# A change to a kernel

A Trainium2 kernel in raw Bass. Each change is traced through the code before it is run; then its result is given, and at the end why.

## The inputs

From the reference program:

~~~python
D_MODEL = 1024
BATCH = 1
SEQ = 256
DEPTH = 1
GRID_W = 64
CTX_LEN = 256
D_MIX = D_MODEL
CONV_CH = D_MIX // 2
CONV_WIDTH = 31
N_HEADS = 8
HEAD_DIM = (D_MIX - CONV_CH) // N_HEADS
ATTN_W = N_HEADS * HEAD_DIM
NA_ROWS = 8
NA_COLS = 16
QB_W = 16
KB_W = 32
N_EXPERTS = 16
D_EXPERT = 2048
EC_FACTOR = 2
N_MOD = 6
EPS = 1e-6
NEG_INF = -1e30
W_IN_COLS = 2 * CONV_CH + 3 * ATTN_W
DEPTH_2 = 2
CHUNK = 64
Q_BLOCK = 128
N_A_LAYERS = DEPTH_2 // 2
N_B_LAYERS = DEPTH_2 - N_A_LAYERS
NEG = -1e30
A_HEADS = 16
A_HEAD_DIM = D_MODEL // A_HEADS
IDX_HEADS = 8
IDX_DIM = 64
TOPK_MAX = 256
A_IN_COLS = A_HEADS * A_HEAD_DIM + 2 * A_HEAD_DIM + IDX_HEADS * IDX_DIM + IDX_DIM + IDX_HEADS
N_BUCKETS = 32
MAX_DISTANCE = 128
B_HEADS = 16
QK_NOPE = 64
QK_ROPE = 32
QK_DIM = QK_NOPE + QK_ROPE
V_DIM = 64
KV_LORA = 256
Q_LORA = 384
ROPE_THETA = 10000.0
D_FF = 4 * D_MODEL
_drawn_inputs = setup_inputs
def setup_inputs(seed=0):
    out = dict(first_inputs(seed))
    for name, value in second_inputs(seed + 1).items():
        if name != "x":
            out[name + "_2"] = value
    return out
def setup_inputs(seed=0):
    import zlib
    import numpy as np
    out = dict(_drawn_inputs(seed))
    spreads = {}
    factors = {'norm_mix_g': 3.491,
     'conv_b': 2.843,
     'conv_ln_g': 3.9,
     'conv_ln_b': 3.824,
     'rpb': 5.154,
     'norm_ffn_g': 2.805,
     'a_q_norm_2': 8.0,
     'a_k_norm_2': 8.0,
     'kv_norm_2': 8.0,
     'kv_lora_norm_2': 8.0,
     'k_norm_2': 8.0,
     'b_attn_norm_2': 8.0,
     'b_q_lora_norm_2': 8.0,
     'b_q_norm_2': 8.0}
    for name, (base, spread) in spreads.items():
        noise = np.random.default_rng([zlib.crc32(name.encode()), seed]).standard_normal(out[name].shape)
        drawn = base * np.exp(spread * noise) if base else spread * noise
        out[name] = jnp.asarray(drawn.astype(out[name].dtype))
    for name, factor in factors.items():
        out[name] = (out[name] * factor).astype(out[name].dtype)
    return out
~~~

## The kernel

This version passes the check below. Parts that the changes do not touch are left out, as marked.

~~~python
from contextlib import ExitStack
import numpy as np
import concourse.bass as bass
from concourse import mybir
F32 = mybir.dt.float32
F32R = mybir.dt.float32r
ALU = mybir.AluOpType
ACT = mybir.ActivationFunctionType
AX = mybir.AxisListType.X
P = 128
T = 256
NT = T // P
D = 1024
KD = D // P
# ... lines 15 to 17 left out
GRID_W = 64
CONV_CH = 512
TAPS = 31
PAD = TAPS // 2
NA_HEADS = 8
NA_ROWS, NA_COLS = 8, 16
HD = 64
RPB_R, RPB_C = 2 * NA_ROWS - 1, 2 * NA_COLS - 1
# ... lines 26 to 28 left out
CAP = 2 * T // N_EXP
# ... lines 30 to 37 left out
QK_NOPE, QK_ROPE, QK_DIM = 64, 32, 96
# ... lines 39 to 46 left out
C_ID, C_TRI, C_ONE, C_IOTA, C_COL, C_COS, C_SIN, C_REV, C_CHR, C_END = (
# ... lines 48 to 50 left out
V_CB, V_LG, V_LB, V_KVL, V_QL, V_AQ, V_AK, V_KN, V_QN, V_END = 72, 76, 80, 84, 86, 89, 90, 91, 92, 93
# ... lines 52 to 83 left out
class Banks:
    def __init__(self, full, free, chunk_used):
        self.full, self.free, self.chunk_used = full, free, chunk_used
        self.fills, self.signals, self.at, self.last, self.marks = [0] * 8, [0] * 8, {}, 7, {}
    def add(self, name, chunk=None, among=range(8)):
# ... lines 89 to 91 left out
        self.last = b
# ... lines 93 to 99 left out
    def filled(self, name):
        b, _, n, chunk = self.at[name]
        return (self.full[b], n) if chunk is None else (self.chunk_used, chunk + 1)
    def fill_sem(self, name):
        return self.full[self.at[name][0]]
    def drain_sem(self, name):
        return self.free[self.at[name][0]]
    def wait_free(self, eng, name):
        b, n, _, _ = self.at[name]
        if n:
            eng.wait_ge(self.free[b], n)
    def wait_all_free(self, eng, mark, among=range(8)):
# ... lines 112 to 116 left out
        self.eng, self.sem, self.n, self.turn = eng, sem, 0, 0
# ... lines 118 to 125 left out
def two_blocks(nc, I, out, rel_scratch):
    ctx = ExitStack()
    with ctx:
        def sb(name, shape, dtype=F32, scope=ctx):
            return scope.enter_context(nc.sbuf_tensor(name, shape, dtype))
        sems = {}
        def sem(name):
            if name not in sems:
                sems[name] = ctx.enter_context(nc.semaphore(name))
            return sems[name]
        REGIONS = {"ring": [SLOTS, SLOT], "xn": [NT, D], "feat": [4096], "big": [6144], "mid": [4096], "low": [4096],
                   "prob": [2048]}
        with ExitStack() as overlay:
            ring, xn, feat, big, mid, low, prob = (sb(n, [P] + w, scope=overlay) for n, w in REGIONS.items())
# ... lines 140 to 168 left out
        ident, tri, ones, reverse, chkmask_r = (con[:, c:c + P] for c in (C_ID, C_TRI, C_ONE, C_REV, C_CHR))
        iota, colmask = con[:, C_IOTA:C_IOTA + CAP], con[:, C_COL:C_COL + GRID_W]
        eps, warm = stat(1), stat(1)
        ctxt = cut(low, 0, NT, D)
        sg = cut(low, 2048, 4, T)
        acc = cut(low, 3072, 4, T)
        ytm = cut(low, 2048, NT, CONV_CH)
        g1bc, g2y = cut(low, 0, D), low[:, 1024:1536]
        mixT = cut(feat, 0, KD, T)
        bias = cut(big, 0, NT, NA_HEADS, T)
# ... lines 179 to 181 left out
        modrow = [prob[:, 0:512], big[:, 4608:5120], big[:, 4096:4608]]
        brow2 = big[:, 5632:6144]
        bias_row = [brow[:, 0, :], brow[:, 1, :], brow2]
        xnf = xn[:, :, :].rearrange("p t d -> p (t d)")
        qT1 = cut(xnf, 0, 4, T)
# ... lines 187 to 193 stand in the diff
        sgx, xsT, hid, hidT = low[:, 1536:2048], cut(low, 2048, KD, CAP), low[:, 2304:2816], cut(low, 2816, 4, P)
        S4, gst, ysb = low[:, 3328:3584], cut(low, 3584, NT, 4, CAP), prob[:, 1024:1536]
        affT, work16 = low[0:N_EXP, 3840:4096], prob[0:N_EXP, 1536:1792]
        hA = cut(prob, 0, KD, T)
# ... lines 198 to 228 left out
        def chunk(src):
# ... lines 230 to 234 left out
        proj = {}
# ... lines 236 to 306 left out
        chunk_used = sem("chunk_used")
        banks = Banks([sem(f"bank_full{b}") for b in range(8)], [sem(f"bank_free{b}") for b in range(8)], chunk_used)
        def group(*names, chunk=None, among=range(8)):
            for i, name in enumerate(names):
                banks.add(name, chunk if i == len(names) - 1 else None, among)
# ... lines 312 to 315 left out
        lower = range(4)
        group("a0", "a1", chunk=proj["a"], among=lower)
        group(*(f"cT{i}" for i in range(4)), among=range(4, 8))
        group("g0", among=lower)
        group("g1", chunk=proj["g"], among=lower)
        group("mod1", among=[6], chunk=mods[1, 3])
# ... lines 322 to 346 stand in the diff
                group(f"{name}0{n}")
            for n in range(2):
                group(f"{name}1{n}", chunk=cs[n])
        out_groups("wo", wo1)
        banks.mark("sums")
        group(*(f"x2T{i}" for i in range(4)), "lg", "ab2", "affT", "mkT", "pos", among=range(4))
        banks.mark("experts")
        group(*(f"hT{i}" for i in range(4)), among=range(6))
# ... lines 355 to 361 left out
        group("qiT0", "qiT1", "wi", "kiT", "kT", "ix0", "ix1", "ix2", "ix3", "ix4", "ix5",
              among=[b for b in unscored if b != held_back])
# ... lines 364 to 366 left out
        def pair_groups(pre, beside={}):
# ... lines 368 to 408 left out
        in_parts += ["ckvT", "dqT0", "dqT1"] + [f"m1T{i}" for i in range(4)]
        pool_split = [pa_c[3]] + wo2 + [first_mlp[0]] + wo3 + [first_mlp[1]]
        def high_no(n):
# ... lines 412 to 425 stand in the diff
        def bk(name):
            return bank[banks.bank(name)]
        GATE, UP, MISC, TURN = bank[0], bank[1], bank[2], bank[3]
# ... lines 429 to 432 left out
        norms = {n: tuple(stat(NT) for _ in range(3)) for n in ("rx", "rc", "r2", "rf", "ra", "rm0", "rb", "rm1", "rkv", "rq", "rkr")}
        half_ss = stat(NT * 2).rearrange("p (t d) -> p t d", t=NT)
        ra_eps = stat(NT)
        ln_st, ln_mv, ln_sd, ln_r = stat(2 * 6), stat(2 * 2), stat(2), stat(2)
# ... lines 437 to 441 left out
        at_m, at_s, at_r = (stat(8).rearrange("p (b h) -> p b h", b=4) for _ in range(3))
# ... lines 443 to 445 left out
        def _(sp):
            def stream(n, src, reuse=0, turn=0):
                if last_user(n, slot(n)):
                    sp.wait_ge(chunk_used, last_user(n, slot(n)) + turn)
                sp.dma_start(held_as(n, src), src).then_inc(slot_full[slot(n)], 16)
            sp.dma_start(ident, I["constants"][:, C_ID:C_ID + P]).then_inc(sem("ld_ident"), 16)
            sp.dma_start(x[:, :, :], I["x"][0].rearrange("(t p) d -> p t d", p=P)).then_inc(sem("ld_x"), 16)
# ... lines 453 to 456 left out
            sp.wait_ge(chunk_used, last_user(n, slot(n)))
            sp.dma_start(a_rows[0], chunks[n][:, 0:4, :]).then_inc(sem("a_first"), 16)
            stream(mods[0, 3], chunks[mods[0, 3]])
            sp.dma_start(a_rows[1], chunks[n][:, 4:8, :]).then_inc(slot_full[slot(n)], 16)
            sp.dma_start(ctxt, I["ctx"][0].rearrange("(t p) d -> p t d", p=P)).then_inc(sem("ld_ctx"), 16)
            sp.dma_start(con[:, C_TRI:C_END], I["constants"][:, C_TRI:C_END]).then_inc(sem("ld_con"), 16)
            for n in range(proj["a"] + 1, FIRST_EXP):
                stream(n, chunks[n])
            def expert_src(e, i):
                if i < 8:
                    w = I["w_gate" if i < 4 else "w_up"][0, e, 2 * P * (i % 4):2 * P * (i % 4 + 1), :]
                else:
                    w = I["w_down"][0, e, 4 * P * (i - 8):4 * P * (i - 7), :]
# ... lines 470 to 476 stand in the diff
            for i in range(PER_EXP):
                stream(FIRST_EXP + PER_EXP + i, expert_src(1, i))
            with sp.Fori(2, N_EXP) as e:
# ... lines 480 to 495 left out
            for t in range(NT):
                sp.wait_ge(sem("x_out"), t + 1)
                sp.dma_start(out[0, t * P:(t + 1) * P, :], x[:, t, :]).then_inc(sem("st_out"), 16)
            sp.wait_ge(sem("st_out"), 16 * NT)
        @block.gpsimd
        def _(pool):
# ... lines 502 to 506 left out
            def weights_low(n):
                width = width_of(n)
                pool.wait_ge(sem("w_high"), split_no(n) + 1)
# ... lines 510 to 522 stand in the diff
            low_a, raw_a, high_a = a_parts(1)
# ... lines 524 to 535 stand in the diff
            pool.wait_ge(sem("xf"), 2 * NT)
            pool.wait_ge(sem("rel_saved"), 16)
            pool.dma_start(strips, bass.AP(rel_scratch.tensor, 0, [[1, P], [REL, HEADS], [1, 384]]))\
                .then_inc(sem("ld_strips"), 16)
            pool.memset(low[:, 3072:3840], 0.0).then_inc(sem("pad_cleared"), 1)
# ... lines 541 to 564 left out
            def split_both(n):
# ... lines 566 to 568 left out
                pool.wait_ge(chunk_used, last_user(n, high_slot(n)))
                for part in range(8):
                    cs = slice(width * part, width * (part + 1))
                    pool.tensor_copy(high(n, 8 * width)[:, cs], loaded(n, 8 * width)[:, cs]).then_inc(sem("w_high_pool"), 1)
                    pool.wait_ge(sem("w_high_pool"), 8 * wo3.index(n) + part + 1)
# ... lines 574 to 576 left out
            for rows, at, after in ((kT3, C_MK, dq_c), (qT3, C_MQ, uq_c[1])):
                pool.wait_ge(chunk_used, after + 1)
# ... lines 579 to 584 left out
        def _(act):
# ... lines 586 to 614 left out
            def rms(name, src, junk, width, ready=None, tiles=range(NT)):
                ss, rs, _ = norms[name]
# ... lines 617 to 628 left out
            act.wait_ge(sem("eps"), 1)
# ... lines 630 to 650 left out
            def inputs_high(who, name):
                for i in range(4):
# ... lines 653 to 655 left out
                    for k in (2 * i, 2 * i + 1):
                        last = act.activation(hx[who][0][:, k, :], bk(f"{name}{i}")[:, (k % 2) * T:(k % 2 + 1) * T], ACT.Identity,
                                              bias=mvec(0, who, k), scale=A1[:, who, k:k + 1])
# ... lines 659 to 663 left out
            for half in range(2):
                act.wait_ge(*(loads(proj["a"]) if half else (sem("a_first"), 16)))
# ... lines 666 to 674 left out
            for dst, src in ((kn_bc, I["k_norm_2"].rearrange("(a d) -> a d", a=1)), (qn_bc, I["b_q_norm_2"])):
                act.dma_start(dst[:, :], src[:, QK_NOPE:].to_broadcast([P, QK_ROPE])).then_inc(sem("ld_kn"), 16)
# ... lines 677 to 682 left out
            weights_high(proj["k"])
            for i in range(2):
                act.wait_ge(*banks.filled(f"q{i}"))
                act.activation(qT1[:, 2 * i:2 * i + 2, :].rearrange("p a (t b) -> p (a t) b", t=NT)[:, :, ::-1],
                               bk(f"q{i}")[:, :].rearrange("p (a b) -> p a b", a=4), ACT.Copy, scale=HD ** -0.5).then_inc(banks.drain_sem(f"q{i}"), 1)
# ... lines 688 to 725 stand in the diff
                    act.wait_ge(sem(pre + "_max"), i + 1)
                    for h in range(heads):
                        last = act.activation(pexp[i % 3][:, h * n:(h + 1) * n], bk(f"{pre}S{i}")[:, h * n:(h + 1) * n],
                                              ACT.Exp, bias=at_m[:, i % 4, h:h + 1], scale=scale(i, h) if scale else 1.0,
                                              accum_out=at_s[:, i % 4, h:h + 1])
                    last.then_inc(banks.drain_sem(f"{pre}S{i}"), 1)
                def high_out(j):
                    rows, tokens = pair_rows(j)
                    act.wait_ge(*banks.filled(f"{pre}X{j}"))
                    act.activation(parts_out[0][:, rows, tokens],
                                   bk(f"{pre}X{j}")[:, 0:T].rearrange("p (a b) -> p a b", a=2), ACT.Copy).then_inc(sem(pre + "_hi"), 1)
                exp(0)
                for i in range(N_AT):
                    if i + 1 < N_AT:
                        exp(i + 1)
                    n = tile_step(i)[1] * 2 // P
                    act.wait_ge(*banks.filled(f"{pre}T{i}"))
                    act.activation(pT[i % 4][:, 0:n, :], bk(f"{pre}T{i}")[:, 0:n * P].rearrange("p (a b) -> p a b", a=n),
                                   ACT.Copy).then_inc(banks.drain_sem(f"{pre}T{i}"), 1)
                    if i >= 3 and i % 2:
                        high_out((i - 3) // 2)
# ... lines 747 to 757 stand in the diff
                    last = act.activation(mixT[:, m, :], bk(f"yT{i}")[:, (m % 2) * T:(m % 2 + 1) * T], ACT.Silu,
                                          bias=vT[:, V_LB + m:V_LB + m + 1], scale=vT[:, V_LG + m:V_LG + m + 1])
                last.then_inc(banks.drain_sem(f"yT{i}"), 1)
            def parts_high(name, dst, n=4, v=None):
                for i in range(n):
                    act.wait_ge(*banks.filled(f"{name}{i}"))
                    if v is None:
                        last = act.activation(dst[0][:, 2 * i:2 * i + 2, :],
# ... lines 766 to 771 left out
            def mlp_units(layer):
                n0 = 2 * N_FC * layer
                def units(c, turn=0):
                    for half in range(2):
                        if half == 0:
                            act.wait_ge(sem("ml_up"), turn + (N_FC * layer + c + 1))
                        else:
                            act.wait_ge(chunk_used, 2 * turn + (mlp_chunk(layer, c, False) + 1))
# ... lines 780 to 795 left out
            for i in (1, 3):
                act.wait_ge(*banks.filled(f"x2T{i}"))
                for k in (2 * i, 2 * i + 1):
                    last = act.activation(hA[:, k, :], bk(f"x2T{i}")[:, (k % 2) * T:(k % 2 + 1) * T], ACT.Identity,
                                          bias=B2[:, k:k + 1], scale=A2[:, k:k + 1])
                last.then_inc(banks.drain_sem(f"x2T{i}"), 1)
            act.wait_ge(sem("lg_max"), 1)
            for t in range(NT):
                last = act.activation(aff[:, t, :], bk("lg")[:, t * N_EXP:(t + 1) * N_EXP], ACT.Exp, bias=lg_m[:, t:t + 1],
                                      accum_out=lg_s[:, t:t + 1])
# ... lines 806 to 810 left out
            ss, rs, _ = norms["rf"]
            for t in range(NT):
                act.wait_ge(sem("ex_sum"), NT * (N_EXP - 1) + t + 1)
                for d in range(2):
                    act.activation(xn[:, t, 512 * d:512 * d + 512], SUM[2 * t + d][:, :], ACT.Square,
                                   accum_out=half_ss[:, t, d:d + 1]).then_inc(sem("rf_halves"), 1)
            for t in range(NT):
                act.wait_ge(sem("xf"), 2 * t + 2)
                z_ss, z_root, _ = norms["ra"]
# ... lines 820 to 905 left out
            for t in range(NT):
                last = act.activation(cut(prob, 1300, NT, QK_ROPE)[:, t, :], ckr[:, t, KV_LORA:], ACT.Square,
                                      accum_out=ss_kr[:, t:t + 1])
# ... lines 909 to 927 left out
            def query_latents(half, tiles):
                for t in tiles:
                    for m in range(2):
                        g, h = f"uq{t}{2 * half + m}", 8 * half + 4 * m
                        src = bk(g)[:, 0:4 * QK_DIM].rearrange("p (a b) -> p a b", a=4)
# ... lines 933 to 964 left out
        def _(pe):
# ... lines 966 to 970 left out
            def end(ins, name):
                ins.then_inc(chunk_used if banks.at[name][3] is not None else banks.fill_sem(name), 1)
# ... lines 973 to 1017 left out
            def mod_products(r, kp):
                n = mods[r, kp]
                need(n)
                if kp == 0:
                    banks.wait_free(pe, f"mod{r}")
                for kk in range(2):
                    k = 2 * kp + kk
                    for j in range(4):
                        last = pe.matmul(bk(f"mod{r}")[32 * j:32 * j + 32, :], sc[:, k, :],
                                         held(n, 2)[:, kk, 512 * j:512 * j + 512], start=(k == 0), stop=(k == KD - 1))
                used(last)
# ... lines 1029 to 1052 left out
            def feature_major(name, n, inputs):
# ... lines 1054 to 1056 left out
                for i, (m, h) in enumerate(tiles):
# ... lines 1058 to 1060 left out
                    for k in range(KD):
# ... lines 1062 to 1066 left out
                            if k % 2 == 0:
                                pe.wait_ge(*drained(f"xT{k // 2}"))
                        last = split_product(bk(g)[:, (i % 2) * T:(i % 2 + 1) * T],
                                             [w[:, k, m * P:(m + 1) * P] for w in split_as(n, KD, 512)],
# ... lines 1071 to 1076 stand in the diff
                if name != "v":
                    feature_major(name, proj[name], hx if name == "k" else hx[0:1])
# ... lines 1079 to 1084 stand in the diff
                elif name != "v":
                    mod_products(1, "gqkv".index(name))
            def mod_broadcast(i):
                n = (4, 5, 10, 11)[i]
                j = n % 4
# ... lines 1090 to 1129 stand in the diff
                    scores(i)
                def turn_out(j):
                    rows, tokens = pair_rows(j)
                    t = j // 4
                    pe.wait_ge(*drained(f"{pre}O{8 * t + rows.stop - 1}"))
# ... lines 1135 to 1141 left out
                for i in range(N_AT + 2):
                    if i + 2 < N_AT:
                        score_group(i + 2)
                    if i < N_AT:
                        n = tile_step(i)[1]
                        pe.wait_ge(*drained(f"{pre}S{i}"))
# ... lines 1148 to 1151 left out
                    if 0 < i <= N_AT:
                        pe.wait_ge(*drained(f"{pre}T{i - 1}"))
                        banks.wait_free(pe, f"{pre}O{i - 1}")
                        nb = tile_step(i - 1)[0] + 1
                        for h in range(2):
                            for b in range(nb):
                                last = pe.matmul(bk(f"{pre}O{i - 1}")[:, HD * h:HD * (h + 1)], pT[(i - 1) % 4][:, h * nb + b, :],
                                                 outputs(i - 1, h, b), start=(b == 0), stop=(b == nb - 1))
                        end(last, f"{pre}O{i - 1}")
                    if i >= 3 and i % 2:
                        turn_out((i - 3) // 2)
# ... lines 1163 to 1200 stand in the diff
                if ks[0] == 0:
                    pe.wait_ge(*drained("yT1"))
                for t in range(NT):
# ... lines 1204 to 1341 left out
            for g in range(6):
                t, n, heads = index_group(g)
# ... lines 1344 to 1348 left out
            def sa_scores(i):
                t, n, _ = tile_step(i)
# ... lines 1351 to 1483 left out
            def la_scores(i):
                t, n, _ = tile_step(i)
# ... lines 1486 to 1500 left out
        def _(dve):
            link = Link(dve, sem("dve_order"))
            def split(ap, a):
                return ap.rearrange("p (a b) -> p a b", a=a)
            def normed(name, dst, src, width, t):
                _, rs, rr = norms[name]
# ... lines 1507 to 1536 left out
            dve.memset(eps, EPS).then_inc(sem("eps"), 1)
# ... lines 1538 to 1550 left out
            def mod_row(r):
                dve.wait_ge(*banks.filled(f"mod{r}"))
                dve.wait_ge(sem("ld_brow"), 64)
                dve.tensor_tensor(modrow[r], bk(f"mod{r}")[:, :], bias_row[r], ALU.add)\
                    .then_inc(banks.drain_sem(f"mod{r}"), 1)
            def mod_columns(r):
                dve.wait_ge(*banks.filled(f"modT{r}"))
                src = bk(f"modT{r}")[:, :].rearrange("p (c j g) -> p c j g", c=4, j=4)[:, :, :, 0:2]
                dve.tensor_copy(modT[:, r, :, :, :], src).then_inc(banks.drain_sem(f"modT{r}"), 1)
# ... lines 1560 to 1608 left out
            def conv(i):
# ... lines 1610 to 1612 left out
                def tap(b, j, out):
                    m = 2 * i + b
                    dve.wait_ge(sem("conv_tap"), n0 + 2 * j + (b - 1))
                    dve.scalar_tensor_tensor(out=out, in0=vpad[:, m, bass.ds(j, T)], scalar=cw[:, m, bass.ds(j, 1)],
                                             in1=run[b], op0=ALU.mult, op1=ALU.add).then_inc(sem("conv_tap"), 1)
                for b in range(2):
                    m = 2 * i + b
                    dve.tensor_scalar(run[b], vpad[:, m, 0:T], cw[:, m, 0:1], vT[:, V_CB + m:V_CB + m + 1],
                                      ALU.mult, ALU.add).then_inc(sem("conv_tap"), 1)
# ... lines 1622 to 1630 left out
            dve.wait_ge(sem("conv_tap"), 4 * TAPS)
            def broadcast_row(i):
                dve.wait_ge(*banks.filled(f"bc{i}"))
                rows = slice(0, P) if i < 2 else slice(64 * (i - 2), 64 * (i - 1))
                dst = g1bc[:, 512 * i:512 * (i + 1)] if i < 2 else g2y[rows, :]
                dve.tensor_copy(dst, bk(f"bc{i}")[rows, :]).then_inc(banks.drain_sem(f"bc{i}"), 1)
            def conv_moments():
                for t in range(NT):
                    dve.wait_ge(*banks.filled(f"yc{t}"))
                    last = dve.bn_stats(ln_st[:, 6 * t:6 * t + 6], bk(f"yc{t}")[:, :])
                link(last)
                for t in range(NT):
                    last = dve.bn_aggr(ln_mv[:, 2 * t:2 * t + 2], ln_st[:, 6 * t:6 * t + 6])
                last.then_inc(sem("ln_var"), 1)
            def conv_normed():
                dve.wait_ge(sem("ln_sd"), 1)
                link(dve.reciprocal(ln_r, ln_sd))
                for t in range(NT):
# ... lines 1649 to 1691 stand in the diff
                    s = split(bk(f"{pre}S{i}")[:, 0:2 * n], 2)
                    dve.wait_ge(*banks.filled(f"{pre}S{i}"))
                    if add_biases:
                        add_biases(i, s)
                    last = dve.tensor_reduce(at_m[:, i % 4, :], s, AX, ALU.max, negate=True)
                    if scales:
                        link(last)
                        last = dve.tensor_tensor(at_m[:, i % 4, :], at_m[:, i % 4, :], scales(i), ALU.mult)
                    last.then_inc(sem(pre + "_max"), 1)
                def output(i):
                    dve.wait_ge(*drained(f"{pre}S{i}"))
                    link(dve.reciprocal(at_r[:, i % 4, :], at_s[:, i % 4, :]))
                    dve.wait_ge(*banks.filled(f"{pre}O{i}"))
                    first = HD * head_at(i, 0)
                    dve.tensor_tensor(split(token_out[:, i // 8, first:first + 2 * HD], 2), split(bk(f"{pre}O{i}")[:, 0:2 * HD], 2),
                                      at_r[:, i % 4, :].unsqueeze(2).to_broadcast([P, 2, HD]), ALU.mult)                        .then_inc(banks.drain_sem(f"{pre}O{i}"), 1)
                def low_out(j):
                    rows, tokens = pair_rows(j)
                    dve.wait_ge(sem(pre + "_hi"), j + 1)
# ... lines 1711 to 1714 left out
                for i in range(N_AT):
                    if i + 1 < N_AT:
                        maxima(i + 1)
                    if i:
                        output(i - 1)
                    if i >= 4 and i % 2 == 0:
                        low_out((i - 4) // 2)
                    if between:
                        between(i)
# ... lines 1724 to 1749 stand in the diff
                dve.wait_ge(*drained(name))
            scale_vector(A2[:, :], 4, 0, V_FFN)
            for j in range(2):
# ... lines 1753 to 1776 left out
            dve.tensor_reduce(lg_m, split(bk("lg")[:, 0:NT * N_EXP], NT), AX, ALU.max, negate=True).then_inc(sem("lg_max"), 1)
            dve.wait_ge(*drained("lg"))
            link(dve.reciprocal(lg_r, lg_s))
            dve.tensor_tensor(aff, aff, lg_r.unsqueeze(2).to_broadcast([P, NT, N_EXP]), ALU.mult).then_inc(sem("aff"), 1)
# ... lines 1781 to 1787 left out
            def take_largest(values, rest, m8, rounds):
                for r in rounds:
                    src = rest if r else values
# ... lines 1791 to 1905 left out
            def index_sum(g):
                t, n, heads = index_group(g)
# ... lines 1908 to 1949 left out
            def sa_bias(i, s):
                t, n, _ = tile_step(i)
# ... lines 1952 to 1964 left out
            def gained_low(n, gain, ks):
                if ks[0] == 0:
                    dve.wait_ge(sem("w_high"), high_no(n) + 1)
                w, hi, lo = held_as(n, chunks[n]), *split_as(n, KD, width_of(n) // KD)
# ... lines 1969 to 1973 left out
            def mlp(layer, done, norm=None):
                parts_low(f"m{layer}T", hA2, v=V_MLP + KD * layer)
                def units(c, blocks=0):
                    for half in range(2):
                        dve.wait_ge(sem("ml_relu"), 2 * blocks + (2 * N_FC * layer + 2 * c + half + 1))
                        r = relu_sb[half]
                        hi, lo = (u[:, 2 * half:2 * half + 2, :].rearrange("p a b -> p (a b)") for u in uT[c % 3])
# ... lines 1981 to 2090 left out
            def query_turn(part):
                if part:
                    dve.wait_ge(sem("q3"), 1)
                qr = Q3[:, :, hn * part:hn * part + hn, QK_NOPE:]
# ... lines 2095 to 2148 left out
~~~

## The check

Each version is built for the chip and then run in the instruction-level simulator with its race detector on. The run must end, and the outputs must be finite and agree with the reference within bounds. A version can fail by a data race, a semaphore race, a deadlock, NaN or inf, wrong values, a read of memory that it has not written, or a refusal by the build. The simulator fills memory that was never written with NaN and refuses most reads of bytes that still belong to an earlier tile.

## Change 1, to the kernel above

~~~diff
--- before.py
+++ after.py
@@ -187,7 +187,11 @@
         kT1 = cut(mid, 0, 4, 512)
         v1 = cut(mid, 2048, 4, 512)
         browf = brow[:, :, :].rearrange("p a b -> p (a b)")
-        pexp = [browf[:, 512 * i:512 * i + 512] for i in (0, 2, 1)]
+        pexp = [browf[:, 512 * i:512 * i + 512] for i in range(3)]
+        na_p = [pexp[0], pexp[2], xnf[:, 1024:1536], pexp[1]]
+        SPAN = (T // GRID_W - 1) * RPB_C + GRID_W
+        bias_at = [(0, 0, NA_HEADS, prob[:, 512:512 + NA_HEADS * SPAN]), (1, 0, 4, xnf[:, 1024:1024 + 4 * SPAN]),
+                   (1, 4, 4, low[:, 2048:2048 + 4 * SPAN])]
         pT = [cut(prob, 512 * i, 4, P) for i in range(4)]
         tmp = low[:, 1536:2048]
         G, Gw, gfin = cut(big, 4096, NT, 512), cut(big, 5120, NT, 512), cut(prob, 0, D)
@@ -322,25 +326,30 @@
         group("q0", "q1", chunk=proj["q"], among=lower)
         group("k0", "k1", "k2", "k3", chunk=proj["k"], among=lower)
         V_ORDER = (2, 3, 0, 1)
-        group(*(f"v{i}" for i in V_ORDER), chunk=proj["v"], among=lower)
+        group(*(f"v{i}" for i in V_ORDER[0:3]), among=lower)
+        group("yc0", "yc1", among=[4, 5])
+        group(f"v{V_ORDER[3]}", chunk=proj["v"], among=lower)
         N_AT = 16
-        MODS_AT = (2, 5, 8, 11)
-        def attention_groups(pre, n, among=range(8), beside={}):
-            group(f"{pre}S0", f"{pre}S1", among=among)
-            for i in range(n + 1):
-                if i + 2 < n:
-                    group(f"{pre}S{i + 2}", among=among)
-                if i < n:
-                    group(f"{pre}T{i}", among=among)
-                if i:
-                    group(f"{pre}O{i - 1}", among=among)
-                for name, b in beside.get(i, ()):
-                    group(name, among=[b] if b else among)
-        TURN1, ROW0, ROW1, CONV_TURN, TURN2, ROWS23 = 1, 3, 5, 12, 13, 15
+        N_NA = NT * NA_HEADS // 2
+        MODS_AT = (1, 3, 5)
+        TURN1, ROW0, ROW1, LAST_TURN = 0, 1, 2, 7
         group("mod2", among=[7], chunk=mods[2, 3])
-        attention_groups("na", N_AT, range(6), {
-            TURN1: [("modT1", 6)], ROW0: [("bc0", 6)], ROW1: [("bc1", 6)], CONV_TURN: [("yc0", None), ("yc1", None)],
-            TURN2: [("modT2", 6)], ROWS23: [("bc2", 6), ("bc3", 7)]})
+        def na_score_groups(j):
+            for h in range(2):
+                group(f"naS{j}{h}", among=[2 * (j % 2) + h])
+        na_score_groups(0)
+        na_score_groups(1)
+        for j in range(N_NA + 1):
+            if j < N_NA:
+                for h in range(2):
+                    group(f"naT{j}{h}", among=[4 + h])
+            if j:
+                group(f"naO{j - 1}", among=[4])
+            if j + 2 < N_NA:
+                na_score_groups(j + 2)
+            for name, b in {TURN1: [("modT1", 6)], ROW0: [("bc0", 6)], ROW1: [("bc1", 6)],
+                            LAST_TURN: [("modT2", 6), ("bc2", 7), ("bc3", 0)]}.get(j, ()):
+                group(name, among=[b])
         group("yT0", "yT1")
         def out_groups(name, cs):
             for n in range(2):
@@ -412,14 +421,10 @@
             return split_no(n) - (0 if n < FIRST_EXP else sum(m < n for m in wo3))
         def hi_out(name):
             return sem("hi_out"), in_parts.index(name) + 1
-        def local_step(i):
-            return i // 8, 2 * T, 1
         def tile_step(i):
             return i // 8, P * (i // 8 + 1), 2
-        def na_out(i):
-            t, h = i // 8, i % 8
-            p0 = HD * (h % 2)
-            return (mixT[p0:p0 + HD, 4 + h // 2, t * P:(t + 1) * P][:, ::-1], bk(f"naO{i}")[p0:p0 + HD, 0:P])
+        def na_pair(j):
+            return j // 4, j % 4
         def drained(name):
             b, n, _, _ = banks.at[name]
             return banks.free[b], n + 1
@@ -470,7 +475,7 @@
                 return w.rearrange("(p k) n -> p k n", p=P)
             for i in range(PER_EXP):
                 if slot(FIRST_EXP + i) in (X_MID, X_BIG):
-                    sp.wait_ge(*banks.filled(f"naO{N_AT - 1}"))
+                    sp.wait_ge(*banks.filled(f"naO{N_NA - 1}"))
                 if slot(FIRST_EXP + i) == X_FEAT:
                     sp.wait_ge(chunk_used, wo1[1] + 1)
                 stream(FIRST_EXP + i, expert_src(0, i))
@@ -510,13 +515,13 @@
                 pool.tensor_tensor(low_part(n, width), loaded(n, width), high(n, width).bitcast(F32), ALU.subtract)\
                     .then_inc(sem("w_low_in"), 1)
             rpb = I["rpb"]
-            def bias_rows(qr):
-                for h in range(NA_HEADS):
-                    p0 = GRID_W * (1 - qr % 2)
-                    src = bass.AP(rpb.tensor, (h * RPB_R + NA_ROWS - 1 - qr) * RPB_C + NA_COLS - GRID_W,
-                                  [[1, GRID_W], [RPB_C, T // GRID_W], [1, GRID_W]])
-                    dst = bias[p0:p0 + GRID_W, qr // 2, h, :].rearrange("p (r c) -> p r c", c=GRID_W)
-                    pool.dma_start(dst, src).then_inc(sem("ld_bias"), 16)
+            def bias_rows(t, h0, n, dst):
+                for odd in range(2):
+                    qr = 2 * t + odd
+                    p0 = GRID_W * (1 - odd)
+                    src = bass.AP(rpb.tensor, (h0 * RPB_R + NA_ROWS - 1 - qr) * RPB_C + NA_COLS - GRID_W,
+                                  [[1, GRID_W], [RPB_R * RPB_C, n], [1, SPAN]])
+                    pool.dma_start(dst[p0:p0 + GRID_W, :].rearrange("p (h c) -> p h c", c=SPAN), src).then_inc(sem("ld_bias"), 16)
             def a_parts(half):
                 return [half_of(v(proj["a"], SLOT), half) for v in (low_part, loaded, high)]
             pool.wait_ge(sem("w_high"), 1)
@@ -524,12 +529,11 @@
             pool.tensor_tensor(low_a, raw_a, high_a.bitcast(F32), ALU.subtract).then_inc(sem("w_low_in"), 1)
             for name in "gqk":
                 weights_low(proj[name])
-            pool.wait_ge(chunk_used, proj["g"] + 1)
-            bias_rows(0)
-            bias_rows(1)
+            pool.wait_ge(sem("rc_root"), NT)
+            pool.wait_ge(*drained("a1"))
+            for part in bias_at:
+                bias_rows(*part)
             weights_low(proj["v"])
-            bias_rows(2)
-            bias_rows(3)
             pool.wait_ge(*banks.filled("lg"))
             gf = I["norm_final_g"].rearrange("(a d) -> a d", a=1)
             pool.dma_start(gfin, gf.to_broadcast([P, D])).then_inc(sem("ld_gfin"), 16)
@@ -688,38 +692,38 @@
             weights_high(proj["v"])
             act.wait_ge(sem("rel_saved"), 16)
             for dst, name, order in ((kT1, "k", range(4)), (v1, "v", V_ORDER)):
+                if name == "v":
+                    act.wait_ge(sem("ln_var"), 1)
+                    act.activation(ln_sd, ln_mv.rearrange("p (t a) -> p t a", t=2)[:, :, 1], ACT.Sqrt, bias=eps)\
+                        .then_inc(sem("ln_sd"), 1)
                 for i in order:
                     act.wait_ge(*banks.filled(f"{name}{i}"))
                     if name == "v":
                         act.wait_ge(*banks.filled("v3"))
                     act.activation(dst[:, i, :], bk(f"{name}{i}")[:, :], ACT.Copy)\
                         .then_inc(banks.drain_sem(f"{name}{i}"), 1)
-            def attend(pre, step, out, signal, last_exp=None):
-                def exp(i):
-                    _, n, heads = step(i)
-                    act.wait_ge(sem(pre + "_max"), i + 1)
-                    for h in range(heads):
-                        last = act.activation(pexp[i % 3][:, h * n:(h + 1) * n], bk(f"{pre}S{i}")[:, h * n:(h + 1) * n],
-                                              ACT.Exp, bias=at_m[:, i % 4, h:h + 1], accum_out=at_s[:, i % 4, h:h + 1])
-                    last.then_inc(banks.drain_sem(f"{pre}S{i}"), 1)
-                def output(i):
-                    dst, src = out(i)
-                    act.wait_ge(*banks.filled(f"{pre}O{i}"))
-                    act.activation(dst, src, ACT.Copy).then_inc(signal(i), 1)
-                exp(0)
-                for i in range(N_AT):
-                    if i + 1 < N_AT:
-                        exp(i + 1)
-                        if i + 2 == N_AT and last_exp:
-                            last_exp()
-                    _, n, heads = step(i)
-                    n = heads * n // P
-                    act.wait_ge(*banks.filled(f"{pre}T{i}"))
-                    act.activation(pT[i % 4][:, 0:n, :], bk(f"{pre}T{i}")[:, 0:n * P].rearrange("p (a b) -> p a b", a=n),
-                                   ACT.Copy).then_inc(banks.drain_sem(f"{pre}T{i}"), 1)
-                    if i:
-                        output(i - 1)
-                output(N_AT - 1)
+            def attend_local():
+                def exps(j):
+                    for h in range(2):
+                        act.wait_ge(sem("na_max"), 2 * j + h + 1)
+                        act.activation(na_p[2 * (j % 2) + h], bk(f"naS{j}{h}")[:, :], ACT.Exp, bias=at_m[:, j % 4, h:h + 1],
+                                       accum_out=at_s[:, j % 4, h:h + 1]).then_inc(banks.drain_sem(f"naS{j}{h}"), 1)
+                def output(j):
+                    t, c = na_pair(j)
+                    act.wait_ge(*banks.filled(f"naO{j}"))
+                    act.activation(mixT[:, 4 + c, t * P:(t + 1) * P][:, ::-1], bk(f"naO{j}")[:, 0:P], ACT.Copy)\
+                        .then_inc(banks.drain_sem(f"naO{j}"), 1)
+                exps(0)
+                for j in range(N_NA):
+                    if j + 1 < N_NA:
+                        exps(j + 1)
+                    for h in range(2):
+                        act.wait_ge(*banks.filled(f"naT{j}{h}"))
+                        act.activation(pT[2 * (j % 2) + h], bk(f"naT{j}{h}")[:, :].rearrange("p (a b) -> p a b", a=4),
+                                       ACT.Copy).then_inc(banks.drain_sem(f"naT{j}{h}"), 1)
+                    if j:
+                        output(j - 1)
+                output(N_NA - 1)
             def attend_pairs(pre, parts_out, between=None, scale=None):
                 def exp(i):
                     _, n, heads = tile_step(i)
@@ -747,11 +751,7 @@
                     if between:
                         between(i)
                 high_out(7)
-            def conv_deviation():
-                act.wait_ge(sem("ln_var"), 1)
-                act.activation(ln_sd, ln_mv.rearrange("p (t a) -> p t a", t=2)[:, :, 1], ACT.Sqrt, bias=eps)\
-                    .then_inc(sem("ln_sd"), 1)
-            attend("na", local_step, na_out, lambda i: banks.drain_sem(f"naO{i}"), conv_deviation)
+            attend_local()
             for i in range(2):
                 act.wait_ge(*banks.filled(f"yT{i}"))
                 for m in (2 * i, 2 * i + 1):
@@ -1071,6 +1071,13 @@
                                              [v[:, k, :] for v in h], k == 0, k == KD - 1)
                     if i % 2 == 1:
                         end(last, g)
+            def conv_turn():
+                pe.wait_ge(sem("conv_tap"), 4 * TAPS)
+                for t in range(NT):
+                    banks.wait_free(pe, f"yc{t}")
+                    for m in range(4):
+                        last = pe.transpose(bk(f"yc{t}")[:, m * P:(m + 1) * P], acc[:, m, t * P:(t + 1) * P], ident)
+                    end(last, f"yc{t}")
             for name in "agqkv":
                 if name == "k":
                     pe.wait_ge(*drained("cT3"))
@@ -1079,6 +1086,8 @@
                 else:
                     need_split(proj["v"])
                     for i in V_ORDER:
+                        if i == V_ORDER[3]:
+                            conv_turn()
                         token_major_split(f"v{i}", hx[i // 2], split_as(proj["v"], KD, 512), (i % 2) * P, 512)
                 if name == "a":
                     turn_tokens(ctxt, "cT", ready="rc_xn")
@@ -1090,40 +1099,44 @@
                 banks.wait_free(pe, f"bc{i}")
                 end(pe.matmul(bk(f"bc{i}")[:, :], ones[32 * j:32 * j + 1, :], modrow[n // 4][32 * j:32 * j + 1, :],
                               start=True, stop=True), f"bc{i}")
-            def conv_turn():
-                pe.wait_ge(sem("conv_tap"), 4 * TAPS)
-                for t in range(NT):
-                    banks.wait_free(pe, f"yc{t}")
-                    for m in range(4):
-                        last = pe.transpose(bk(f"yc{t}")[:, m * P:(m + 1) * P], acc[:, m, t * P:(t + 1) * P], ident)
-                    end(last, f"yc{t}")
-            def attend(pre, step, scores, outputs, between=None):
-                def score_group(i):
-                    banks.wait_free(pe, f"{pre}S{i}")
-                    _, n, heads = step(i)
-                    for h in range(heads):
-                        q, k = scores(i, h)
-                        last = pe.matmul(bk(f"{pre}S{i}")[:, h * n:(h + 1) * n], q, k, start=True, stop=True)
-                    end(last, f"{pre}S{i}")
-                score_group(0)
-                score_group(1)
+            def attend_local(between):
+                def scores(j):
+                    t, c = na_pair(j)
+                    for h in range(2):
+                        banks.wait_free(pe, f"naS{j}{h}")
+                    for h in range(2):
+                        p0 = HD * h
+                        end(pe.matmul(bk(f"naS{j}{h}")[:, :], qT1[p0:p0 + HD, c, t * P:(t + 1) * P], kT1[p0:p0 + HD, c, :],
+                                      start=True, stop=True), f"naS{j}{h}")
+                def outputs(j):
+                    t, c = na_pair(j)
+                    for h in range(2):
+                        pe.wait_ge(*drained(f"naT{j}{h}"))
+                    banks.wait_free(pe, f"naO{j}")
+                    for b in range(4):
+                        for h in range(2):
+                            n = HD * (2 * c + h)
+                            last = pe.matmul(bk(f"naO{j}")[HD * h:HD * (h + 1), 0:P], v1[:, b, n:n + HD], pT[2 * (j % 2) + h][:, b, :],
+                                             start=(b == 0), stop=(b == 3))
+                    end(last, f"naO{j}")
+                scores(0)
+                scores(1)
                 mod_products(1, 3)
-                for i in range(N_AT + 1):
-                    if i + 2 < N_AT:
-                        score_group(i + 2)
-                    if i < N_AT:
-                        _, n, heads = step(i)
-                        pe.wait_ge(sem(pre + "_probs"), i + 1)
-                        banks.wait_free(pe, f"{pre}T{i}")
-                        for b in range(heads * n // P):
-                            last = pe.transpose(bk(f"{pre}T{i}")[:, b * P:(b + 1) * P], pexp[i % 3][:, b * P:(b + 1) * P], ident)
-                        end(last, f"{pre}T{i}")
-                    if i:
-                        pe.wait_ge(*drained(f"{pre}T{i - 1}"))
-                        banks.wait_free(pe, f"{pre}O{i - 1}")
-                        end(outputs(i - 1), f"{pre}O{i - 1}")
-                    if between:
-                        between(i)
+                mod_products(2, 0)
+                for j in range(N_NA + 1):
+                    if j < N_NA:
+                        for h in range(2):
+                            pe.wait_ge(sem("na_probs"), 2 * j + h + 1)
+                            banks.wait_free(pe, f"naT{j}{h}")
+                            for b in range(4):
+                                last = pe.transpose(bk(f"naT{j}{h}")[:, b * P:(b + 1) * P],
+                                                    na_p[2 * (j % 2) + h][:, b * P:(b + 1) * P], ident)
+                            end(last, f"naT{j}{h}")
+                    if j:
+                        outputs(j - 1)
+                    if j + 2 < N_NA:
+                        scores(j + 2)
+                    between(j)
             def attend_pairs(pre, scores, outputs, token_out, order, between=None):
                 def score_group(i):
                     banks.wait_free(pe, f"{pre}S{i}")
@@ -1163,38 +1176,27 @@
                     if between:
                         between(i)
             pe.wait_ge(sem("ld_con"), 16)
-            def na_scores(i, _):
-                h, p0 = i % 8, HD * (i % 2)
-                return qT1[p0:p0 + HD, h // 2, (i // 8) * P:(i // 8 + 1) * P], kT1[p0:p0 + HD, h // 2, :]
             pe.wait_ge(*drained("q1"))
             pe.wait_ge(*drained("k3"))
             pe.wait_ge(*drained("v3"))
-            def na_outputs(i):
-                h, (_, out_at) = i % 8, na_out(i)
-                for b in range(4):
-                    last = pe.matmul(out_at, v1[:, b, HD * h:HD * (h + 1)], pT[i % 4][:, b, :], start=(b == 0), stop=(b == 3))
-                return last
-            def na_between(i):
-                if i == TURN1:
+            def na_between(j):
+                if j == TURN1:
                     mod_turn(1)
-                if i in MODS_AT:
-                    mod_products(2, MODS_AT.index(i))
-                if i == ROW0:
+                if j in MODS_AT:
+                    mod_products(2, 1 + MODS_AT.index(j))
+                if j == ROW0:
                     mod_broadcast(0)
-                if i == ROW1:
+                if j == ROW1:
                     mod_broadcast(1)
-                if i == CONV_TURN:
-                    conv_turn()
-                if i == TURN2:
+                if j == LAST_TURN:
                     mod_turn(2)
-                if i == ROWS23:
                     mod_broadcast(2)
                     mod_broadcast(3)
-            attend("na", local_step, na_scores, na_outputs, na_between)
+            attend_local(na_between)
             pe.wait_ge(*drained("yc0"))
             pe.wait_ge(*drained("yc1"))
             turn_tokens(ytm, "yT", 2)
-            pe.wait_ge(*drained(f"naO{N_AT - 1}"))
+            pe.wait_ge(*drained(f"naO{N_NA - 1}"))
             for c in wo1:
                 need(c)
             for ks in ((4, 5, 6, 7), (0, 1, 2, 3)):
@@ -1649,43 +1651,44 @@
                     dve.tensor_scalar(ytm[:, t, :], bk(f"yc{t}")[:, :], ln_mv[:, 2 * t:2 * t + 1], ln_r[:, t:t + 1],
                                       ALU.subtract, ALU.mult).then_inc(banks.drain_sem(f"yc{t}"), 1)
             dve.wait_ge(sem("ld_con"), 16)
-            dve.wait_ge(sem("ld_bias"), 16 * NA_HEADS * T // GRID_W)
-            for t in range(NT):
-                v = bias[:, t, :, :].rearrange("p h (r c) -> p (h r) c", c=GRID_W)
-                last = dve.tensor_tensor(v, v, colmask.unsqueeze(1).to_broadcast([P, 32, GRID_W]), ALU.add)
+            dve.wait_ge(sem("ld_bias"), 16 * 2 * len(bias_at))
+            rows_of = T // GRID_W
+            dve.wait_ge(chunk_used, proj["g"] + 1)
+            for t, h0, n, held_rows in bias_at:
+                windows = bass.AP(held_rows.tensor, held_rows.offset, [held_rows.ap[0], [SPAN, n], [RPB_C, rows_of], [1, GRID_W]])
+                last = dve.tensor_tensor(bias[:, t, h0:h0 + n, :].rearrange("p h (r c) -> p h r c", c=GRID_W), windows,
+                                         colmask.unsqueeze(1).unsqueeze(1).to_broadcast([P, n, rows_of, GRID_W]), ALU.add)
             link(last)
-            def attend(pre, step, add_biases, out=None, between=None):
-                def maxima(i):
-                    _, n, heads = step(i)
-                    s = split(bk(f"{pre}S{i}")[:, 0:heads * n], heads)
-                    dve.wait_ge(*banks.filled(f"{pre}S{i}"))
-                    add_biases(i, s)
-                    dve.tensor_reduce(at_m[:, i % 4, 0:heads], s, AX, ALU.max, negate=True).then_inc(sem(pre + "_max"), 1)
-                def probabilities(i):
-                    _, n, heads = step(i)
-                    dve.wait_ge(*drained(f"{pre}S{i}"))
-                    r = at_r[:, i % 4, 0:heads]
-                    link(dve.reciprocal(r, at_s[:, i % 4, 0:heads]))
-                    for h in range(heads):
-                        p = pexp[i % 3][:, h * n:(h + 1) * n]
-                        last = dve.tensor_scalar(p, p, r[:, h:h + 1], None, ALU.mult)
-                    last.then_inc(sem(pre + "_probs"), 1)
-                def low_outputs(i):
-                    dve.wait_ge(sem(pre + "_hi"), i + 1)
-                    hi, src = out(i, 0)
-                    dve.tensor_tensor(out(i, 1)[0], src, hi.bitcast(F32), ALU.subtract).then_inc(banks.drain_sem(f"{pre}O{i}"), 1)
-                maxima(0)
-                for i in range(N_AT):
-                    if i + 1 < N_AT:
-                        maxima(i + 1)
-                    probabilities(i)
-                    if out and i >= 2:
-                        low_outputs(i - 2)
-                    if between:
-                        between(i)
-                if out:
-                    low_outputs(N_AT - 2)
-                    low_outputs(N_AT - 1)
+            conv_moments()
+            conv_normed()
+            def attend_local(between):
+                def maximum(j, h):
+                    t, c = na_pair(j)
+                    s = bk(f"naS{j}{h}")
+                    dve.wait_ge(*banks.filled(f"naS{j}{h}"))
+                    link(dve.tensor_tensor(s[:, 0:T], s[:, 0:T], bias[:, t, 2 * c + h, :], ALU.add))
+                    dve.tensor_reduce(at_m[:, j % 4, h:h + 1], s[:, :], AX, ALU.max, negate=True).then_inc(sem("na_max"), 1)
+                def probabilities(j, h):
+                    dve.wait_ge(*drained(f"naS{j}{h}"))
+                    r, p = at_r[:, j % 4, h:h + 1], na_p[2 * (j % 2) + h]
+                    link(dve.reciprocal(r, at_s[:, j % 4, h:h + 1]))
+                    dve.tensor_scalar(p, p, r, None, ALU.mult).then_inc(sem("na_probs"), 1)
+                for h in range(2):
+                    maximum(0, h)
+                for j in range(N_NA):
+                    if j == 0:
+                        maximum(1, 0)
+                        probabilities(0, 0)
+                        probabilities(0, 1)
+                        mod_row(1)
+                        maximum(1, 1)
+                    else:
+                        for h in range(2):
+                            if j + 1 < N_NA:
+                                maximum(j + 1, h)
+                        for h in range(2):
+                            probabilities(j, h)
+                    between(j)
             def attend_pairs(pre, add_biases, token_out, parts_out, between=None, scales=None):
                 def maxima(i):
                     _, n, _ = tile_step(i)
@@ -1724,26 +1727,17 @@
                 output(N_AT - 1)
                 low_out(6)
                 low_out(7)
-            def na_bias(i, s):
-                link(dve.tensor_tensor(s[:, 0, 0:T], s[:, 0, 0:T], bias[:, i // 8, i % 8, :], ALU.add))
-            def na_between(i):
-                if i == TURN1 - 1:
-                    mod_row(1)
-                if i == TURN1 + 1:
+            def na_between(j):
+                if j == TURN1 + 1:
                     mod_columns(1)
-                if i == ROW0 + 1:
+                if j == ROW0 + 1:
                     broadcast_row(0)
-                if i == ROW1 + 1:
+                if j == ROW1 + 1:
                     broadcast_row(1)
-                if i == MODS_AT[3] + 1:
+                if j == MODS_AT[2] + 1:
                     mod_row(2)
-                if i == CONV_TURN + 1:
-                    conv_moments()
-                if i == TURN2 + 1:
-                    mod_columns(2)
-                if i == N_AT - 1:
-                    conv_normed()
-            attend("na", local_step, na_bias, between=na_between)
+            attend_local(na_between)
+            mod_columns(2)
             broadcast_row(2)
             broadcast_row(3)
             for name in ("modT1", "modT2"):
~~~

### Trace

1. Hunks in order.
 - Buffers: `pexp` is reordered. `na_p` spans brow thirds 0, 2 and 1 plus `xnf[1024:1536]`. `bias_at` stages rows in `prob`, `xnf` and `low`.
 - Groups: `yc0/yc1` move to banks 4 and 5 before the last v group. `naS` uses banks 0-3, `naT` 4/5, `naO` 4, the side groups 6, 7 and 0.
 - Helpers: `na_pair` replaces `local_step` and `na_out`. SP waits on `naO7`.
 - Pool: six bias DMAs, after `rc_root` and `drained("a1")`.
 - ACT: `ln_sd` moves between k and v; `attend_local` is new.
 - PE: `conv_turn` runs before v1; `attend_local` and `na_between` are new.
 - DVE: bias expansion, conv moments and norm move ahead of attention, then the new loop.

2. Staging sizes. `SPAN` = 3*31+64 = 157. Eight heads take 1256 columns, `prob[512:1768]`, below 2048. Four heads take 628: `xnf[1024:1652]` and `low[2048:2676]`. `qT1` ends at `xnf` 1024, and `acc` begins at `low` 3072. Sizes fit.

3. Same bias values? The old element was base + p + 31r + c per head. The new one has head step `RPB_R * RPB_C` = 465, and s up to 156 = 31*3+63. The windows step `[SPAN, n], [RPB_C, 4], [1, 64]`, so s = 31r+c. `qr = 2*t+odd` and `p0 = 64*(1-odd)` reproduce the old placement. The lowest address is (7-3)*31-48 = 76, the highest (105+7)*31-48+63+156 = 3643, under 3720. The largest window index is 7*157+156 = 1255. Values and bounds agree.

4. Is the DVE add legal? Each operand has a partition dimension and three free ones. The Trainium skill's VectorE operand page gives tensor-tensor three 3-D patterns, and its SBUF page keeps the partition count apart from the step pairs. Later steps stay within a row. Shapes are [P, n, 4, 64] on all three operands. All start at partition 0.

5. Are the staging bytes dead? `a1` drained implies that the x features were projected, so the PE has read `xn`. `rc_root >= NT` follows the context squares, whose junk target is in lines left out. `sg` overlaps `low[2048:2676]`; the GLU product that drains `a1` is also left out, as are any earlier users of `prob[512:1768]` and the step by which `rc_root` counts. These lines cannot be checked. Completion is counted: 3 parts * 2 DMAs * 16 = 96, equal to `16 * 2 * len(bias_at)`. The write into `big` is still held by `chunk_used >= proj["g"]+1`, now on DVE.

6. Reuse of the staging. ACT writes `na_p[2]` after `na_max >= 3`, later than `link(last)` of the expansion. `pT[1..3]` are written after `naT`, which needs `na_probs`, also later. `ytm` at `low` 2048 is written by `conv_normed`, past the same link. Staging closes.

7. Can the early conv turn deadlock? PE computes v2, v3, v0, then waits for `conv_tap` and fills yc0/yc1. ACT drains k0-k3 first, then waits `ln_var`. DVE reaches `conv_moments` after `ld_bias`; the pool's waits depend only on earlier work. If the allocator gives v1 a bank still held by v2, v3 or v0, PE waits for ACT's v drain. ACT needs only `ln_var`, fed by yc filled before v1, so there is no cycle. `naT00` and `naT01` then wait for yc0/yc1, drained by `conv_normed` after `ln_sd`.

8. First trips of attention. PE issues scores(0) in banks 0/1, scores(1) in 2/3, `mod_products(1, 3)`, then `(2, 0)`; chunk order is as before. DVE does maximum(0,0), (0,1), (1,0), probabilities(0,0), (0,1), `mod_row(1)`, maximum(1,1). Does exps(1,1), writing `pexp[1]` = brow row 1, destroy `bias_row[1]`? It waits `na_max >= 4`, signalled by maximum(1,1), whose `link` follows `mod_row(1)` on DVE. That read is finished. `na_probs` counts 1 and 2 then release `naT00/naT01`.

9. Bank 4 order: yc0, naT00, naT10, naO0, naT20, naO1, and so on. PE at j=1: transposes naT10 after naT00 drains, then outputs(0) waits until naT10 drains. ACT at j=1: exps(2), drain naT10/naT11, then output(0). exps(2) needs naS20, issued by PE at the end of j=0 once exps(0) drained bank 0. PE can proceed. At j=2 naT20 waits for ACT's drain of naO0, which ACT does before its own naT20.

10. Probability reuse. exps(2) overwrites `na_p[0]` and `na_p[1]` only after ACT saw naT00/naT01 filled. `pT[0]` is rewritten at j=2 after output(0) saw naO0 filled. The `at_m` and `at_s` indices repeat after four pairs. These are ordered.

11. Matmul placement. The two score matmuls use row tiles 0 and 64 but go to different banks, so the skill's row-tile collision does not arise. Outputs interleave two accumulation groups in bank 4, partitions 0-63 and 64-127. The skill's PSUM page confines a first-matmul clear to the quadrants written, so neither clears the other. Head 2c+h lands at 64h in `mixT[:, 4+c]`, the old layout.

12. Was the v buffer complete? PE's explicit wait on the v copies names only `v3`, while v0 and v1 drain later. outputs(0) waits for naT00 drained, which ACT does after all v copies. That closes the read.

13. Side groups, middle and end. PE turns mod1 at j=0; DVE drains `modT1` in between(1) after probabilities(1), which is all PE needs to reach bc0. bc0 and bc1 drain at j=2 and 3. `mods[2,3]` is consumed at j=5, and `mod_row(2)` runs at DVE j=6. PE at j=7 turns into bank 6, then fills bc2 in bank 7 (free after `mod_row(2)`) and bc3 in bank 0 (naS60 drained). DVE drains all three after its loop. naO7 comes later on PE, so SP's wait covers the last reads of `modrow`, `kT1` and `v1`.

14. Later groups start from a different last bank. yT and wo wait through `wait_free`; the allocator body is left out. Nothing printed shows a break.

15. Weighing. No printed line yields a fault. The riskiest new access is the staging in `xnf` and `low`, guarded by `rc_root` and `drained("a1")`; among reuses it is `na_p[3]` over `bias_row[1]`, closed by maximum(1,1) standing after `mod_row(1)`. The forecast is a pass, with a race on an unseen staging owner as the main remaining risk.

Verdict before the run: it passes the check (chance of passing: 77 in 100).

### Result

The version passed the check. It also gave the right result on a Trainium2 chip.

## Why change 1 passed

A near version deadlocked:

~~~text
DeadlockException: Deadlock detected!
simulate(): machine quiescent with 41 timeline(s) still parked — deadlock:
  core 0 I-2213: parked on SemWait { wait: SyncWait { sync_type: semaphore, id: 118, ant_name: Some("bank_free0"), wait_mode: sem_ge_imm, wait_value: Some(6), wait_reg: None }, receive_overhead_ns: 29 }
  core 0 I-2230: parked on Devic
~~~

From that version to this one:

~~~diff
--- before.py
+++ after.py
@@ -1652,7 +1652,7 @@
                                       ALU.subtract, ALU.mult).then_inc(banks.drain_sem(f"yc{t}"), 1)
             dve.wait_ge(sem("ld_con"), 16)
-            dve.wait_ge(sem("ld_bias"), 16 * NA_HEADS * T // GRID_W)
+            dve.wait_ge(sem("ld_bias"), 16 * 2 * len(bias_at))
             rows_of = T // GRID_W
-            dve.wait_ge(sem("chunk_used"), proj["g"] + 1)
+            dve.wait_ge(chunk_used, proj["g"] + 1)
             for t, h0, n, held_rows in bias_at:
                 windows = bass.AP(held_rows.tensor, held_rows.offset, [held_rows.ap[0], [SPAN, n], [RPB_C, rows_of], [1, GRID_W]])
~~~

The count on `ld_bias` is the place that could most easily have broken. The change replaces 32 bias DMAs with six: `bias_rows` now issues two per call, and `for part in bias_at:` calls it three times. Each adds 16, so the semaphore ends at 96. The line that keeps the version right is `dve.wait_ge(sem("ld_bias"), 16 * 2 * len(bias_at))`, which waits for exactly 96.

The near version kept `16 * NA_HEADS * T // GRID_W`, which is 512. The old code reached that with four calls of eight DMAs; the new code never can. DVE would stop before expanding the bias and before `conv_moments()`. Then `ln_var` is never signalled, ACT stalls ahead of its v drains, and PE stalls on a bank that nothing frees. The message shows a wait on `bank_free0` for 6, likely that downstream PE wait; the printed part does not name the DVE wait.

The other differing line is inert: `sem` returns the cached object, so `sem("chunk_used")` is `chunk_used`.

The rule comes from the code: a wait value must not exceed the increments that can arrive. The DMA page of the Trainium skill adds that only the full 16 per DMA means the data landed, so all six need 96.

The trace in hindsight. The forecast was right. Step 5 decided the point that the near run tests: "3 parts * 2 DMAs * 16 = 96". Step 7 traced the chain through `conv_moments`, `ln_var` and the v drains that a larger wait would break. Step 5 rested on left-out lines for the earlier owners of `prob`, `xnf` and `low`, and on a guess that the gate product drains `a1`. Step 14 left the allocator body open. The pass, and the right result on a chip, settle that neither doubt produced a failure in those runs.

To carry over. When a change alters how many DMAs feed a semaphore, recount calls times DMAs times 16 and compare the total with every wait on that semaphore, including waits on other engines.
